# A change to a kernel

A Trainium2 kernel in Tile. Each change is traced through the code before it is run; then its result is given, and at the end why.

## The inputs

From the reference program:

~~~python
D_MODEL = 1024
BATCH = 1
SEQ = 1024
DEPTH = 1
PLE_DIM = 256
HEAD_DIM = 64
FOX_HEADS = 8
SB_HEADS = 8
FOX_WIDTH = FOX_HEADS * HEAD_DIM
SB_WIDTH = SB_HEADS * HEAD_DIM
D_FF = 2816
Q_BLOCK = 128
EPS = 1e-6
FORGET_BIAS_INIT = 2.0
IN_SIZES = (FOX_WIDTH, FOX_WIDTH, FOX_WIDTH, FOX_HEADS, SB_WIDTH, SB_WIDTH, SB_WIDTH, D_MODEL, D_MODEL)
IN_WIDTH = 3 * FOX_WIDTH + FOX_HEADS + 3 * SB_WIDTH + 2 * D_MODEL
kernel_name = "hybrid_fox_stickbreak_macaron_ple"
_drawn_inputs = setup_inputs
def setup_inputs(seed: int = 0) -> dict:
    key = jax.random.key(seed)
    ks = jax.random.split(key, 24)
    def w(k, shape, fan_in):
        return jax.random.normal(k, shape, jnp.float32) * (fan_in ** -0.5)
    def gain(k, shape):
        return 1.0 + 0.05 * jax.random.normal(k, shape, jnp.float32)
    L = DEPTH
    return {
        "x": jax.random.normal(ks[0], (BATCH, SEQ, D_MODEL), jnp.float32),
        "p": jax.random.normal(ks[1], (DEPTH, BATCH, SEQ, PLE_DIM), jnp.float32),
        "ffn1_norm": gain(ks[2], (L, D_MODEL)),
        "ffn1_w_gate": w(ks[3], (L, D_MODEL, D_FF), D_MODEL),
        "ffn1_w_up": w(ks[4], (L, D_MODEL, D_FF), D_MODEL),
        "ffn1_w_down": w(ks[5], (L, D_FF, D_MODEL), D_FF),
        "mix_norm": gain(ks[6], (L, D_MODEL)),
        "w_in": w(ks[7], (L, D_MODEL, IN_WIDTH), D_MODEL),
        "forget_bias": FORGET_BIAS_INIT + 0.1 * jax.random.normal(ks[8], (L, FOX_HEADS), jnp.float32),
        "q_norm": gain(ks[9], (L, HEAD_DIM)),
        "k_norm": gain(ks[10], (L, HEAD_DIM)),
        "w_branch_fox": w(ks[11], (L, FOX_WIDTH, D_MODEL), FOX_WIDTH),
        "w_branch_sb": w(ks[12], (L, SB_WIDTH, D_MODEL), SB_WIDTH),
        "w_out": w(ks[13], (L, D_MODEL, D_MODEL), D_MODEL),
        "ffn2_norm": gain(ks[14], (L, D_MODEL)),
        "ffn2_w_gate": w(ks[15], (L, D_MODEL, D_FF), D_MODEL),
        "ffn2_w_up": w(ks[16], (L, D_MODEL, D_FF), D_MODEL),
        "ffn2_w_down": w(ks[17], (L, D_FF, D_MODEL), D_FF),
        "ple_norm": gain(ks[18], (L, D_MODEL)),
        "w_ple_gate": w(ks[19], (L, D_MODEL, D_MODEL), D_MODEL),
        "w_ple_proj": w(ks[20], (L, PLE_DIM, D_MODEL), PLE_DIM),
    }
def setup_inputs(seed=0):
    import zlib
    import numpy as np
    out = dict(_drawn_inputs(seed))
    spreads = {}
    factors = {'ffn1_norm': 2.688,
     'forget_bias': 33.536,
     'q_norm': 7.221,
     'k_norm': 7.121,
     'ffn2_norm': 3.37,
     'ple_norm': 56.208}
    for name, (base, spread) in spreads.items():
        noise = np.random.default_rng([zlib.crc32(name.encode()), seed]).standard_normal(out[name].shape)
        drawn = base * np.exp(spread * noise) if base else spread * noise
        out[name] = __import__('jax').numpy.asarray(drawn.astype(out[name].dtype))
    for name, factor in factors.items():
        out[name] = (out[name] * factor).astype(out[name].dtype)
    return out
~~~

## The kernel

This version passes the check below. Parts that the changes do not touch are left out, as marked.

~~~python
from contextlib import ExitStack
from itertools import chain as seq, islice
import types
import concourse.bass as bass
import concourse.tile as tile
from concourse import mybir
from concourse._compat import with_exitstack
from concourse.masks import make_identity
F32 = mybir.dt.float32
F32R = mybir.dt.float32r
BF16 = mybir.dt.bfloat16
AF = mybir.ActivationFunctionType
# ... lines 13 to 15 left out
P = 128
S = 1024
D = 1024
FF = 2816
KD = D // P
NT = S // P
NF = FF // 256
# ... lines 23 to 44 left out
FIRST = (
    ("H", 3, "a"), ("H", 0, "v"), ("H", 4, "v"), ("H", 5, "a"), ("T",), ("L", 4), ("pl", 0, 1, "v"), ("H", 1, "a"), ("H", 2, "a"), ("L", 1), ("L", 3),
    ("c", 0, 0, 0), ("ph", 0, 2), ("c", 0, 0, 1), ("H", 7, "a"), ("L", 5), ("H", 6, "a"), ("pl", 0, 2, "g"), ("L", 7), ("c", 0, 0, 2), ("L", 0), ("q",
    0, "a"), ("L", 2), ("ph", 0, 5), ("q", 1, "a"), ("L", 6), ("ph", 0, 4), ("q", 2, "v"), ("pl", 0, 4, "v"), ("c", 0, 0, 3), ("s1", 1, "v"), ("pl",
    0, 5, "g"), ("q", 3, "a"), ("rs",), ("c", 0, 0, 4), ("c", 0, 0, 5), ("c", 1, 0, 0), ("ph", 1, 1), ("first", 2), ("c", 1, 0, 1), ("c", 1, 0, 2),
    ("first", 1), ("s2", 1, "v"), ("c", 1, 0, 3), ("row",), ("n", 0), ("first", 3), ("ph", 1, 2), ("pl", 1, 2, "g"), ("n", 1), ("c", 1, 0, 4), ("pl",
    1, 1, "g"), ("c", 1, 0, 5), ("high", "12", 1, 0), ("M", 1, 1), ("n", 2), ("first", 0), ("high", "12", 2, 0), ("high", "12", 0, 0), ("n", 3), ("n",
    4), ("n", 5), ("high", "12", 3, 0), ("low", "12", 0, 0), ("low", "12", 1, 0), ("high", 3, 0, 1), ("silu", 1, 0), ("silu", 0, 0), ("n", 6), ("ph",
    1, 5), ("n", 7), ("low", "12", 2, 0), ("ld", 2), ("low", "12", 3, 0), ("high", 3, 1, 1), ("low", 3, 0, 1), ("high", 3, 3, 1), ("diff", 0), ("ph",
    2, 1), ("diff", 2), ("high", 3, 2, 1), ("V", 1, 1), ("low", 3, 1, 1), ("low", 3, 2, 1), ("low", 3, 3, 1), ("high", 5, 0, 0), ("low", 5, 0, 0),
    ("diff", 1), ("high", 5, 1, 0), ("high", 5, 2, 0), ("pl", 2, 1, "v"), ("diff", 3), ("high", 5, 3, 0), ("M", 1, 2), ("low", 5, 1, 0), ("third", 0),
    ("low", 5, 2, 0), ("low", 5, 3, 0), ("c", 0, 1, 0), ("c", 0, 1, 1), ("third", 1), ("second", 0), ("V", 1, 2), ("c", 0, 1, 2), ("high", 6, 0, 1),
    ("third", 2), ("second", 1), ("c", 0, 1, 3), ("c", 0, 1, 4), ("ph", 2, 2), ("third", 3), ("c", 0, 1, 5), ("pl", 1, 5, "v"), ("low", 6, 0, 1),
    ("high", 6, 1, 1), ("silu", 0, 1), ("c", 1, 1, 0), ("ph", 1, 6), ("second", 2), ("s3", 1, "v"), ("c", 1, 1, 1), ("c", 1, 1, 2), ("c", 1, 1, 3),
    ("second", 3), ("pl", 2, 2, "v"), ("s1", 2, "v"), ("low", 6, 1, 1), ("high", 6, 2, 1), ("c", 1, 1, 4), ("high", 6, 3, 1), ("c", 1, 1, 5), ("M", 2,
    1), ("low", 6, 3, 1), ("silu", 1, 1), ("low", 6, 2, 1), ("high", 7, 3, 0), ("s2", 2, "v"), ("pl", 1, 6, "v"), ("M", 1, 5), ("V", 2, 1), ("high",
    7, 0, 0), ("ph", 2, 6), ("low", 7, 0, 0), ("ph", 1, 7), ("M", 2, 2), ("s3", 2, "v"), ("pl", 2, 6, "v"), ("gq",), ("high", 7, 1, 0), ("low", 7, 1,
    0), ("pl", 1, 7, "v"), ("d", 1), ("M", 1, 6), ("V", 1, 5), ("high", 7, 2, 0), ("low", 7, 2, 0), ("ph", 2, 5), ("low", 7, 3, 0), ("ph", 2, 7),
    ("V", 2, 2), ("M", 2, 6), ("s4", 1, "g"), ("d", 0), ("V", 1, 6), ("ph", 1, 3), ("pl", 2, 7, "v"), ("pl", 2, 5, "v"), ("V", 2, 6), ("fourth", 0),
    ("d", 2), ("M", 1, 7), ("M", 2, 5), ("V", 1, 7), ("ph", 1, 4), ("fourth", 1), ("fourth", 2), ("pl", 1, 4, "v"), ("high", 4, 0, 0), ("low", 4, 0,
    0), ("pl", 1, 3, "g"), ("M", 2, 7), ("V", 2, 5), ("ld", 3), ("high", 4, 1, 0), ("low", 4, 1, 0), ("p", 3, 1), ("V", 2, 7), ("M", 1, 3), ("d", 3),
# ... lines 66 to 75 stand in the diff
FQ, FK, FV, FL, SQ, SK, SV, GFOX, GSB = 0, 512, 1024, 1536, 1544, 2056, 2568, 3080, 4104
@with_exitstack
def tile_hybrid_decoder_layer(
    ctx: ExitStack,
    tc: tile.TileContext,
    x, x_rows, p, ffn1_norm, ffn1_w_gate, ffn1_w_up, ffn1_w_down, mix_norm, w_in, forget_bias,
    q_norm, k_norm, w_branch_fox, w_branch_sb, w_out, ffn2_norm, ffn2_w_gate, ffn2_w_up,
    ffn2_w_down, ple_norm, w_ple_gate, w_ple_proj, out,
):
    nc = tc.nc
    cp = ctx.enter_context(tc.tile_pool(name="const", bufs=1))
    st = ctx.enter_context(tc.tile_pool(name="stats", bufs=4))
    sb = ctx.enter_context(tc.tile_pool(name="sb", bufs=2))
    pp = ctx.enter_context(tc.tile_pool(name="pp", bufs=2, space=bass.MemoryType.PSUM))
    dp = ctx.enter_context(tc.tile_pool(name="dram", bufs=1, space=bass.MemoryType.DRAM))
# ... lines 91 to 94 left out
    def slot(tag, shape, dt=F32):
        pad = -shape[-1] % 16
        t = sb.tile([*shape[:-1], shape[-1] + pad], dt, tag=tag, bufs=BUFS[tag], name=nm(tag))
        return t[:, :, :shape[-1]] if pad else t
    def stat(shape, tag, bufs=4):
        return st.tile(shape, F32, tag=tag, bufs=bufs, name=nm(tag))
    ring = [0, 0, 0]
    def bank(tag):
        return pp.tile([P, 512], F32, tag=tag, bufs=PSUM[tag], name=nm("ps"))
    def ps1():
        ring[0] += 1
        return bank(("pt", "pf", "pt", "pf")[ring[0] % 4])
    def ps2():
        ring[1] += 1
        return bank(("sc", "sc", "sc", "av")[ring[1] % 4])
    last = {}
    manual = [False]
    def pe(ins):
        order("pe", ins)
# ... lines 114 to 118 left out
    def f(ap):
        return ap.bitcast(F32)
# ... lines 121 to 130 left out
    def split(hi, lo, src, eng_hi, eng_lo, ordered=False):
# ... lines 132 to 138 left out
    def wraw_load(pieces, nk, n, tag="RAW"):
        raw = slot(tag, [P, nk, n])
        c = 0
        for src in pieces:
# ... lines 143 to 146 left out
    def wsplit(raw, nk, n, tags=("WH", "WL"), eng_lo=nc.gpsimd):
        hi = whigh(raw, nk, n, tags[0])
        return hi, wlow(raw, hi, nk, n, tags[1], eng_lo)
    def whigh(raw, nk, n, tag):
        hi = slot(tag, [P, nk, n], F32R)
        order("wh", nc.scalar.copy(hi[:], raw[:]))
        return hi
    def wlow(raw, hi, nk, n, tag, eng_lo=nc.gpsimd):
        lo = slot(tag, [P, nk, n], F32R)
# ... lines 156 to 159 left out
        for part in parts:
# ... lines 161 to 184 left out
    ad = [dp.tile([NF, P, 7, 512], F32, name=f"hidden_{i}") for i in range(2)]
    def scratch():
        return {"t": [slot("PT", [P, 2, 512]) for _ in range(2)], "n": 0}
    def norm_begin(X, i, half, q, tags=("Q", "Q", "KH", "KH")):
        return {"x": X, "g": gains[:, i, :], "half": half, "q": q, "tags": tags, "w": {}}
    def norm_sq(N, k, eng=nc.gpsimd):
# ... lines 191 to 199 left out
        add = lambda eng: eng.tensor_add(N["acc"], N["acc"], d)
# ... lines 201 to 230 left out
    def norm_low(N, k, eng=nc.vector):
        B = N["B"][k // 4]
# ... lines 233 to 239 left out
        ps = bank("av")
# ... lines 241 to 256 left out
    def rows_high(N, k, dve=False):
        if dve:
            nc.vector.tensor_scalar(N["B"][k // 4][:, 0, k % 4, :], N["v"][k][:], N["g"][:, k:k + 1], None, ALU.mult)
# ... lines 260 to 262 left out
        nc.vector.scalar_tensor_tensor(N["B"][k // 4][:, 1, k % 4, :], N["v"][k][:], N["g"][:, k:k + 1], f(N["B"][k // 4][:, 0, k % 4, :]), ALU.mult, ALU.subtract)
# ... lines 264 to 271 left out
        ps = F.product(1, 1)
        F.evict(1, 1, ps)
        ps = F.product(1, 2)
# ... lines 275 to 301 left out
    def up_step(N, X, dst, F, i, t):
# ... lines 303 to 320 left out
        elif i == 6:
# ... lines 322 to 328 left out
            N[0]["adds"].append(norm_sq(N[1], t, None))
            for k in ((0, 1, 2), (3, 4), (5, 6), (7,))[t]:
                norm_low(N[0], k)
            if t == 3:
                for add in N[0].pop("adds"):
                    add()
    def up_first(N, F):
        F.load(2)
        F.prep(0, 5)
        F.prep(0, 4)
        F.plain(0, 0, (0, 1), False)
        norm_sum(N[1], bank("sc"))
        F.prep(1, 1)
        F.prep(1, 2)
        F.sums(1, nc.vector)
        F.silu(0, 0)
        F.prep(1, 5)
        F.plain(1, 0, (0,))
        norm_row(N[1], bank("av"))
        F.plain(1, 0, (1,), False)
        combos(F)
        F.silu(1, 0)
        products(F)
    def combos(F):
        F.a(0)
        F.b(0, nc.gpsimd)
        F.a(1)
        F.b(1, nc.gpsimd)
        F.a(2)
        F.b(2, nc.gpsimd)
        F.a(3)
        for k in range(3):
            F.b(k)
        F.b(3, nc.vector)
# ... lines 363 to 368 stand in the diff
        eng.tensor_add(s12[:, 0, :], g1[:, 1, :], g2[:, 1, :])
        eng.tensor_sub(s12[:, 1, :], s12[:, 0, :], g1[:, 0, :])
        eng.tensor_sub(s34[:, 0, :], g1[:, 0, :], g1[:, 1, :])
        eng.tensor_sub(s34[:, 1, :], g2[:, 0, :], s12[:, 1, :])
        nc.sync.dma_start(out[:, 3:5, :], s12[:])
        nc.sync.dma_start(out[:, 5:7, :], s34[:])
        return s12
    def make_down(wdown, hid, chunks, scale, sum_tags):
        D_ = {}
        OP = {}
        A_ = {}
# ... lines 380 to 383 left out
        def wd_block(c, k, dh, tags):
            out = []
            for (j0, j1), tag in zip(pairs(c), tags):
                t = slot(tag, [P, 2, 512])[:, 0:j1 - j0, :]
                nc.sync.dma_start(t, wdown[k][:, j0:j1, dh * 512:dh * 512 + 512])
                out.append(t)
            D_[c, k, dh] = out
        def wd_sub(o, a, b):
            for x_, y_, z_ in zip(o, a, b):
                nc.vector.tensor_sub(x_, y_, z_)
        def wd_sums(c, m):
            if m == 1:
                D_[c, "t1"] = [slot(sum_tags[0], [P, 2, 512])[:, 0:j1 - j0, :] for j0, j1 in pairs(c)]
                wd_sub(D_[c, "t1"], D_[c, 0, 1], D_[c, 0, 0])
            elif m == 2:
                D_[c, "t2"] = [slot(sum_tags[1], [P, 2, 512])[:, 0:j1 - j0, :] for j0, j1 in pairs(c)]
                wd_sub(D_[c, "t2"], D_[c, 1, 1], D_[c, "t1"])
            elif m == 3:
                wd_sub(D_[c, 0, 1], D_[c, 1, 1], D_[c, 0, 1])
            else:
                wd_sub(D_[c, 1, 0], D_[c, 1, 0], D_[c, "t2"])
        def load_hid(c, i, held=None):
            raw = A_[c, i] = []
# ... lines 407 to 415 left out
        def operand(c, i, which, k, src):
# ... lines 417 to 420 left out
            split(o[:, 0, k:k + n, :], o[:, 1, k:k + n, :], src, nc.scalar, nc.vector)
            return k + n
        def prep(c, i):
            wt = D_[c, *((0, 0), (1, 0), ("t2",), ("t1",), (1, 1), (0, 1), (1, 0))[i]]
            for which, src in ((1, wt), (0, A_.pop((c, i), ()))):
                k = 0
                for s in src:
                    k = operand(c, i, which, k, s)
            if c + 1 < len(chunks):
                if i == 3:
                    wd_block(c + 1, 0, 0, ("WH", "WH"))
                    wd_block(c + 1, 1, 0, (("RAW", "RAW"), ("WL", "WL"))[(c + 1) % 2])
                elif i == 5:
                    wd_block(c + 1, 0, 1, ("T", "T"))
                    wd_block(c + 1, 1, 1, ("T", "T"))
        def product(c, i, X):
            g = 0 if i in (0, 2, 5, 6) else 1
            fresh = i in (0, 1, 3)
            if fresh:
                groups[g] = [bank(t) for t in (("sc", "sc", "sc", "av"), ("pt", "pf", "pt", "pf"))[g]]
            act, wt = OP.pop((c, i))
            nk = chunks[c][1] - chunks[c][0]
            half, d = PR[i][2]
            def matmuls(t):
                n = 0
                for a, b in ((0, 0), (0, 1), (1, 0)):
                    for k in range(nk):
                        pe(nc.tensor.matmul(groups[g][t][:], wt[:, b, k, t * P:(t + 1) * P], act[:, a, k, :], start=(fresh and n == 0), stop=(i in (6, 1, 4) and n == 3 * nk - 1), skip_group_check=True))
                        n += 1
            def evict(t):
                xs = X[half][:, d * 4 + t, :]
                if scale == 1.0:
                    nc.vector.tensor_add(xs, groups[g][t][:], xs)
                else:
                    nc.vector.scalar_tensor_tensor(xs, groups[g][t][:], scale, xs, ALU.mult, ALU.add)
            return matmuls, evict
        def sums(c, i):
# ... lines 458 to 475 stand in the diff
                nc.sync.dma_start(W[n]["r"][kh][:], src(n)[:, 4 * kh:4 * kh + 4, :])
        def part(n, m):
            r = W[n]["r"]
            one, two = slice(0, P), slice(P, 256)
            if m == 6 or m == 5 and "s" in W[n]:
                return W[n]["s"][:, m - 5]
            return {1: r[0][:, :, one], 5: r[0][:, :, two], 7: r[0][:, :, two], 2: r[1][:, :, one], 3: r[1][:, :, one], 4: r[1][:, :, two]}[m]
        def chunk(f_, half, i):
            if i == 0:
                bank_of["plain", f_] = bank(("pt", "pf")[f_])
            ps = bank_of["plain", f_]
            terms = [(kh, a, b) for kh in (0, 1) for a, b in ((0, 0), (1, 0), (0, 1))]
            kh, a, b = (terms if f_ or half or not rows() else sorted(terms, key=lambda e: e[2]))[i]
            hl, rb = hls[0, ((1, 2), (5, 4))[f_][kh]], B[("12", 3)[kh]] if half else N[0]["B"][kh]
            for k in range(4):
                pe(nc.tensor.matmul(ps[:], hl[:, a, k, :], right(rb, b, k), start=(i == 0 and k == 0), stop=(i == 5 and k == 3)))
        def plain(f_, half, parts=(0, 1), out=True):
            for i in range(3 * parts[0], 3 * parts[-1] + 3):
                chunk(f_, half, i)
            if parts[-1] and out:
                silu(f_, half)
        def silu(f_, half):
            if 0 not in E:
                E[0] = [slot(t, [P, 2, 512]) for t in ("GF", "RN")]
            nc.scalar.activation(E[0][f_][:, half, :], bank_of.pop(("plain", f_))[:], first_fn)
            if first_done is not None and half:
                first_done(0, f_, E[0][f_])
        def sums(n, eng=nc.gpsimd, split_=False):
            sum_one(n, eng)
            sum_two(n, eng)
            if not split_:
                third_sum(n, eng)
        def sum_one(n, eng):
            a21 = part(n, 5)
            W[n]["s"] = slot(tags["sum"].get(n, "RAW"), [P, 2, 4, P])
            eng.tensor_add(part(n, 5), a21, part(n, 4))
        def sum_two(n, eng):
            eng.tensor_sub(part(n, 6), part(n, 5), part(n, 1))
        def third_sum(n, eng):
# ... lines 515 to 537 stand in the diff
                    load(n + 2)
                elif over is not None:
                    over(n + 2 - nm_)
        bank_of = {}
        def product(n, m, cols=slice(0, 512)):
            key = (n, {1: "b", 6: "b", 7: "b", 4: "b", 2: "a", 5: "d", 3: "d"}[m])
            if m in (1, 2, 5):
                bank_of[key] = bank({"b": "sc", "a": "pt", "d": "pf"}[key[1]])
            ps = bank_of[key]
            first, final = m in (1, 2, 5), m in (4, 2, 3)
            hl = hls[n, m]
            if cols.stop == 512:
                del hls[n, m]
            i = 0
            for a, b in ((0, 0), (0, 1), (1, 0)):
                for k in range(4):
                    pe(nc.tensor.matmul(ps[:, cols], hl[:, a, k, :], right(B[m], b, k)[:, cols], start=(first and i == 0), stop=(final and i == 11), skip_group_check=True))
                    i += 1
            return ps
        def home(m):
            tag = tags["B"][m]
            if isinstance(tag, str):
                return slot(tag, [P, 2, 4, 512], F32R)
            return [slot(x_, [P, 2, 512], F32R) for x_ in tag]
# ... lines 562 to 565 left out
        def rows():
            return "rows" in N[0]
        def cut(t, a, j):
            return t[:, a, j:j + 1, :]
        def pieces(m, a, j):
            t = B[m]
            if not isinstance(t, list):
                return [(slice(0, 4), cut(t, a, j))]
            return [(slice(0, 1), t[2 * a + j // 2][:, j % 2:j % 2 + 1, :])]
# ... lines 575 to 577 left out
        def low(m, j, src, eng=nc.vector):
# ... lines 579 to 592 left out
        def combo_a(j):
# ... lines 594 to 601 left out
        def combo_b(j, eng=None):
# ... lines 603 to 611 left out
        def combo_t(j):
# ... lines 613 to 617 left out
        def combo_l(j):
# ... lines 619 to 623 left out
        def combo_u(j):
# ... lines 625 to 628 left out
        def combo_s(j, m):
# ... lines 630 to 635 left out
        def combo_d(j):
            nc.vector.tensor_sub(w(j, 0), f(cut(B[2], 0, j)) if rows() else h0(j, 1), w(j, 1))
        def fourth(j):
            nc.vector.tensor_add(w(j, 0), w(j, 0), f(cut(B[2], 1, j)))
# ... lines 640 to 643 left out
        def piece(name, *args):
            if name == "n":
                norm_mul(N[1], *args)
            elif name == "high":
                m, j, i = args
                if m == 3 and 3 not in B or m == "12" and m not in B:
                    B[1], B[2] = N[0]["B"]
                at_home(m)
                high(m, j, diff(j) if m == 5 else w(j, i))
            elif name == "low":
# ... lines 654 to 657 left out
        def begin(s):
            if s == 0:
                sums(2, nc.vector, True)
                combo_s(0, 7)
            elif s == 1:
                for q in range(1, 4):
                    combo_s(q, 7)
            elif s == 2:
                last_sum(1, nc.vector)
                third_sum(2, nc.vector)
            elif s == 3:
                load(3)
            elif s == 7:
                last_sum(2, nc.vector)
            for j in range(4):
                if s == (2, 2, 3, 3)[j]:
# ... lines 674 to 686 stand in the diff
        U = make_up(N, lambda n: wsrc[n % 2][:, :, n // 2 * 256:n // 2 * 256 + 256], nm_, tags, AF.Silu)
        E = U.E
        def evict(n, m, ps):
            up, j = n % 2, n // 2
            if m == 1:
                E[n] = [slot(t, [P, 2, 512]) for t in tags.get("E", {}).get(n, (("GF", "RN"), ("Y", "Y"))[up])]
            e1, e2 = E[n]
            if m == 1:
                nc.scalar.copy(e1[:, 0, :], ps[:])
            elif m == 6:
                nc.scalar.copy(e1[:, 1, :], ps[:])
            elif m == 7:
                nc.scalar.copy(e2[:, 1, :], ps[:])
                nc.vector.tensor_add(e2[:, 1, :], e2[:, 1, :], U.bank_of[n, "d"][:])
            elif m == 2:
                nc.vector.tensor_add(e1[:, 0, :], e1[:, 0, :], ps[:])
            elif m == 3:
                nc.vector.tensor_add(e1[:, 1, :], e1[:, 1, :], ps[:])
            if not up:
                if m == 7:
                    nc.scalar.activation(e2[:, 1, :], e2[:, 1, :], AF.Silu)
                elif m == 4:
                    nc.scalar.activation(e2[:, 0, :], ps[:], AF.Silu)
                elif m == 3:
                    nc.scalar.activation(e1[:], e1[:], AF.Silu)
                return
            g1, g2 = E[n - 1]
            if m == 7:
                nc.vector.tensor_mul(g2[:, 1, :], g2[:, 1, :], e2[:, 1, :])
            elif m == 4:
                nc.vector.tensor_mul(g2[:, 0, :], g2[:, 0, :], ps[:])
                nc.sync.dma_start(hid[j, :, 1:3, :], g2[:])
            elif m == 3:
                nc.vector.tensor_mul(g1[:], g1[:], e1[:])
                nc.sync.dma_start(hid[j, :, 0, :], g1[:, 0, :])
        def hidden_sums(n, tags):
            j = n // 2
            block_sums(hid[j], *E[n - 1], tags)
            del E[n], E[n - 1]
        down = make_down(wdown, hid, [(0, 4), (4, 7), (7, 11)], 0.5, ("Y", "PT"))
        manual[0] = True
        with tc.manual_schedule():
            U.evict = evict
            U.hidden_sums = lambda n: hidden_sums(n, ("PT", "PT"))
            done = entry(U) or 0
# ... lines 732 to 739 stand in the diff
                    hidden_sums(n, ("PT", "PT"))
                if s + LA < len(seqn):
                    if seqn[s + LA] == (nm_ - 2, 3):
                        down.wd_block(0, 0, 0, ("WH", "WH"))
                        down.load_hid(0, 0)
                if (n, m) == (nm_ - 1, 7):
                    down.wd_block(0, 1, 0, ("RAW", "RAW"))
                    down.load_hid(0, 1)
                    down.prep(0, 0)
                elif (n, m) == (nm_ - 1, 3):
                    down.wd_block(0, 0, 1, ("T", "T"))
                    down.wd_block(0, 1, 1, ("T", "T"))
            down.load_hid(0, 2)
            X = [slot("X", [P, KD, 512]) for _ in range(2)][::-1]
# ... lines 754 to 758 left out
            steps = [(c, i) for c in range(len(down.chunks)) for i in range(7)]
            for s, (c, i) in enumerate(steps):
                if s and s + 2 < len(steps):
                    down.load_hid(*steps[s + 2])
                if s != 1 and s + 1 < len(steps):
                    down.prep(*steps[s + 1])
                matmuls, evict_down = down.product(c, i, X)
                if s == 1:
                    load_resid(1)
                if s == 0:
# ... lines 769 to 772 left out
                    hidden_sums(nm_ - 1, ("KH", "KL"))
                    down.prep(0, 2)
# ... lines 775 to 818 left out
    def weights(cell, ahead=2):
# ... lines 820 to 829 left out
    def v_units(col, extra, cell, new_bank=fill_bank):
        n = 256 + extra
        add_load(cell, lambda: mix_nat([(col, col + n)], NAT))
        def unit(t):
# ... lines 834 to 839 left out
            src = ps[:, :256].rearrange("p (h d) -> p h d", h=4)
# ... lines 841 to 844 left out
    def fox_qk_units(pair, cell, tags=NAT, sq_tag="PT", new_bank=fill_bank):
        add_load(cell, lambda: mix_nat([(FQ + pair * P, FQ + pair * P + P), (FK + pair * P, FK + pair * P + P)], tags))
        def unit(t):
# ... lines 848 to 855 left out
            src = ps[:, :256].rearrange("p (s h d) -> p s h d", s=2, h=2)
# ... lines 857 to 869 left out
    def fill_stacks(stacks, ps, cs, gain=None):
        Q, KH, KL = stacks
# ... lines 872 to 878 left out
        for dst, src in ((Q[a, cs], KH[a, cs]), (Q[b, cs], KL[a, cs]), (KH[a, cs], KH[b, cs]), (KL[a, cs], KL[b, cs])):
# ... lines 880 to 975 left out
    def forget_sums(run):
        to = slot("GF", [P, 2, P])
# ... lines 978 to 980 left out
        ps = [bank("sc"), bank("sc")]
# ... lines 982 to 999 left out
    pend, late = [], []
# ... lines 1001 to 1003 left out
    def scores(step, fill):
        step["pr"] = []
        Q, KH, KL = step["st"]["st"]
        fox = step["fox"]
        def row(i):
# ... lines 1009 to 1011 left out
            T = slot("T", [P, S])
            if fox:
# ... lines 1014 to 1017 left out
                nm_ = 0
            else:
                G = slot(("GF", "RN")[i % 2], [P, S])
# ... lines 1021 to 1038 left out
            else:
                nc.gpsimd.affine_select(T[:, d0:n], T[:, d0:n], [[-1, P]], ALU.is_ge, 0.0, base=-1, channel_multiplier=1)
                def part(kp, T=T, G=G, n=n, d0=d0):
                    c0 = kp * 256
                    c1 = min(c0 + 256, n)
                    z0 = max(c0, 1)
                    if c1 == n:
                        z1 = max(d0, 1)
                        g = G[:, z1:n][:, ::-1]
                        scan(g, g, mask_sb[:, z1 - d0:P][:, ::-1], 1.0, ALU.mult, ALU.max)
                        if z0 < d0:
                            g = G[:, z0:d0][:, ::-1]
                            scan(g, g, g, G[:, d0:d0 + 1], ALU.mult, ALU.bypass)
                        c1 = n - 1
                    else:
                        g = G[:, z0:c1][:, ::-1]
                        scan(g, g, g, G[:, c1:c1 + 1], ALU.mult, ALU.bypass)
                    nc.gpsimd.tensor_mul(T[:, c0:c1], T[:, c0:c1], G[:, c0 + 1:c1 + 1])
# ... lines 1057 to 1069 left out
    def apply(step, fill):
# ... lines 1071 to 1073 left out
        av = bank("av")
        pts = {}
        def transposes(kpair):
# ... lines 1077 to 1084 left out
            pt = slot("PT", [P, 2, 512], F32R)
# ... lines 1086 to 1094 left out
        def values(kpair):
            pt = pts[kpair]
# ... lines 1097 to 1134 left out
        def add():
            ins = nc.vector.tensor_add(ys, av[0:HD, :256], ys)
            if not step["fox"]:
                order("dve", ins)
            if hh == 1 and c % 2 and not step["last"]:
                if step["fox"]:
                    late.append(parts)
                else:
                    parts()
        def parts():
            cs = slice(c // 2 * 512, c // 2 * 512 + 512)
            hi = slot("PT", [P, 512], F32R)
# ... lines 1147 to 1156 left out
    NG = 6
    def mix_start():
# ... lines 1159 to 1165 left out
        N, Xs = [], []
# ... lines 1167 to 1171 left out
        cycle = ("WL", "WL", "WL", "Q", "Q", "PT")
        hl = ["WL", "WL", "WL", "KL"] + ["PT"] * 4 + ["WL", "WL", "WL", "PT"]
# ... lines 1174 to 1177 left out
        E = F.E
        def evict(n, m, ps):
            if m == 1:
                E[n] = [slot(t, [P, 2, 512]) for t in ("GF", "RN")]
            e1, e2 = E[n]
            if m == 1:
                nc.scalar.copy(e1[:, 0, :], ps[:])
            elif m == 6:
                nc.scalar.copy(e1[:, 1, :], ps[:])
            elif m == 7:
                nc.scalar.copy(e2[:, 1, :], ps[:])
                nc.vector.tensor_add(e2[:, 1, :], e2[:, 1, :], F.bank_of[n, "d"][:])
                nc.scalar.activation(e2[:, 1, :], e2[:, 1, :], AF.Sigmoid)
            elif m == 2:
                nc.vector.tensor_add(e1[:, 0, :], e1[:, 0, :], ps[:])
            elif m == 3:
                nc.vector.tensor_add(e1[:, 1, :], e1[:, 1, :], ps[:])
                nc.scalar.activation(e1[:], e1[:], AF.Sigmoid)
                gate_out(n, 0, e1)
            elif m == 4:
                nc.scalar.activation(e2[:, 0, :], ps[:], AF.Sigmoid)
                gate_out(n, 1, e2)
        F.evict = evict
        def begin(i, X):
# ... lines 1202 to 1204 left out
        def end():
            up_first(N, F)
            seqn = up_order(NG)
            L = len(seqn)
# ... lines 1209 to 1225 left out
        return types.SimpleNamespace(begin=begin, step=lambda i, t: up_step(N, Xs, xd, F, i, t), end=end)
    def attention():
# ... lines 1228 to 1251 left out
        p0, p1 = p_units(0, pT, any_bank), p_units(1, pT, any_bank)
        wk = slot("KL", [P, 6, NT * NH])
        sums = forget_logs(wk)
# ... lines 1255 to 1294 left out
        for h, part in enumerate(fill):
            own = f[h] if h < 7 else (s8, s9, s10, s11, s12, s13, s14, s15)[h - 7] if h < 15 else part
            due.append(1 + max(queue.index(u[1]) for u in own))
        state = [0, 0, 0]
        def finish(units, steps=1e9):
# ... lines 1300 to 1307 left out
        for h in range(16):
# ... lines 1309 to 1315 left out
            for c in range(4):
# ... lines 1317 to 1320 left out
                rows = scores(step, take)
                turns = apply(prev.pop(0), take) if len(prev) == 2 else iter(())
# ... lines 1323 to 1338 left out
    A = []
# ... lines 1340 to 1371 left out
    N = []
    xs = x[0].rearrange("(k p) n -> k p n", p=P)
    gqk = cp.tile([P, 1], F32, name="gqk")
    def first_entry(F):
        X = [slot("X", [P, 4, D]) for _ in range(2)]
# ... lines 1377 to 1408 left out
        nc.sync.dma_start(gqk[HD:P, :], k_norm[0].unsqueeze(1))
        lowers, banks_of = {}, {}
        def turns(t, ks):
            rows_turn(N[0], t, ks)
# ... lines 1413 to 1415 left out
        def row():
            norm_row(N[1], bank("av"))
        def scale():
            rs = N[1]["r"] = stat([P, 4], "rs")
            nc.gpsimd.tensor_scalar(ss[:], ss[:], EPS, None, ALU.add)
            nc.gpsimd.tensor_tensor(rs[:], ss[:], mhalf[:, 0:4], ALU.pow)
        def prep_high(n, m):
            lowers[n, m] = F.prep(n, m, True)
        def prep_low(n, m, eng):
            lowers.pop((n, m))(eng)
        def product(n, m):
            banks_of[n, m] = F.product(n, m)
        def evict(n, m):
            F.evict(n, m, banks_of.pop((n, m)))
        def gains_qk():
            nc.gpsimd.tensor_scalar(gqk[0:HD, :], gqk[0:HD, :], HD ** -0.5, None, ALU.mult)
        calls = {"T": last_turn, "row": row, "rs": scale, "ph": prep_high, "pl": prep_low, "p": F.prep, "M": product, "V": evict, "q": square,
                 "H": lambda k, e=nc.scalar: rows_high(N[0], k, e is nc.vector), "L": lambda k: rows_low(N[0], k), "c": F.chunk, "silu": F.silu, "ld": F.load, "gq": gains_qk,
                 "hs": F.hidden_sums, "s1": F.sum_one, "s2": F.sum_two, "s3": F.third_sum, "s4": F.last_sum}
        for t in range(3):
            rows_stat(N[0], t)
            rows_turn(N[0], t, range(7))
        rows_stat(N[0], 3)
        prep_high(0, 1)
        rows_turn(N[0], 3, range(7))
        for name, *args in FIRST:
            args = [{"v": nc.vector, "g": nc.gpsimd, "a": nc.scalar}.get(e, e) for e in args]
            if name in calls:
                calls[name](*args)
# ... lines 1445 to 1451 stand in the diff
    xm = dp.tile([KD, P, S], F32, name="x_mix")
    xe = out[0].rearrange("(k p) n -> k p n", p=P)
    for m in range(5, KD):
        w = wload([kp(w_branch_fox[0])[:, :, m * P:(m + 1) * P]], 4, P)
        A.append(slot(("RN", "Q", "KH")[m - 5], [P, S]))
        for half in range(2):
            ps = bank(("sc", "sc", "sc", "pf", "pt", "pf")[2 * (m - 5) + half])
            run(branch_steps(ps, 0, m, half, w))
            gated(A[m][:, half * 512:half * 512 + 512], ps, 0, m, half)
    oproj = make_down(w_out[0].rearrange("(j k p) n -> k p j n", k=2, p=P), od, [(0, 4)], 1.0, ("WH", "PT"))
    Xm = [slot("X", [P, KD, 512]) for _ in range(2)][::-1]
    gs = {}
    def load_gate(m):
        gs[m] = slot(("T", "T", "T", "T", "KL", "Q", "T", "T")[m], [P, 2, 512])
# ... lines 1466 to 1470 left out
    for m in range(KD):
# ... lines 1472 to 1479 left out
        elif m == 6:
            oproj.prep(0, 0)
        elif m == 7:
# ... lines 1483 to 1495 left out
    N = []
    def second_entry(F):
# ... lines 1498 to 1504 left out
        for i in range(7):
# ... lines 1506 to 1509 left out
            matmuls, evict = oproj.product(0, i, Xm)
# ... lines 1511 to 1527 left out
    def ple_start():
        N, Xs, T = [], [], {}
# ... lines 1530 to 1539 left out
        def finish(n, i, h=slice(0, 2), cols=slice(0, 512), add_in_dma=True):
            e = E[n][i][:, h, cols]
            dst = xe[2 * n + i].rearrange("p (h n) -> p h n", h=2)[:, h, cols]
# ... lines 1543 to 1550 left out
        E = F.E
# ... lines 1552 to 1555 left out
        def evict(n, m, ps):
            if m == 1:
                E[n] = [slot(t, [P, 2, 512]) for t in ({2: ("Y", "Y"), 3: ("KH", "KH")}.get(n, ("GF", "RN")))]
            e1, e2 = E[n]
            if m == 1:
                nc.scalar.copy(e1[:, 0, :], ps[:])
            elif m == 6:
                nc.scalar.copy(e1[:, 1, :], ps[:])
            elif m == 7:
                nc.scalar.copy(e2[:, 1, :], ps[:])
                nc.vector.tensor_add(e2[:, 1, :], e2[:, 1, :], F.bank_of[n, "d"][:])
                sigmoid(e2[:, 1, :], e2[:, 1, :])
            elif m == 2:
                nc.vector.tensor_add(e1[:, 0, :], e1[:, 0, :], ps[:])
                if n == 3:
                    sigmoid(e1[:, 0, :], e1[:, 0, :])
            elif m == 3:
                nc.vector.tensor_add(e1[:, 1, :], e1[:, 1, :], ps[:])
                hs = h1 if n == 3 else slice(0, 2)
                sigmoid(e1[:, hs], e1[:, hs])
            elif m == 4:
                sigmoid(e2[:, 0, :], ps[:])
        F.evict = evict
        late = (slice(0, 512), False)
        AT = {5: [(fetch_two, "RAW")], 6: [(finish, 0, 0), (fetch, 1, 0, "Q"), (fetch, 1, 1, "WH"), (fetch, 2, 1, "T")],
              8: [(finish, 0, 1), (fetch, 2, 0, "T"), (fetch, 3, 0, "Q"), (fetch, 3, 1, "KL")], 10: [(finish, 1, 0), (fetch, 3, 1, "Q", True), (finish, 2, 1, h1)], 11: [(finish, 1, 1)],
              12: [(finish, 2, 0)], 13: [(finish, 3, 0, h0)], 16: [(finish, 3, 1, h1, *late), (finish, 2, 1, h0, *late)], 17: [(finish, 3, 0, h1, *late)]}
        def begin(i, X):
# ... lines 1584 to 1586 left out
        def end():
            fetch(0, 0, "T")
            fetch(0, 1, "T")
            up_first(N, F)
            seqn = up_order(4)
            seqn[11], seqn[16] = seqn[16], seqn[11]
            for s, (n, m) in enumerate(seqn[:-1]):
                evict(n, m, F.product(n, m))
                F.begin(s)
                if s + 4 < len(seqn):
                    F.prep(*seqn[s + 4])
                while sig:
                    sig.pop(0)()
                for fn, *args in AT.get(s, ()):
                    fn(*args)
            ps = F.product(3, 4)
            for cols in (slice(0, 256), slice(256, 512)):
# ... lines 1604 to 1610 stand in the diff
_OUTS = [((1, 1024, 1024), "float32")]
def kernel(**inputs):
    import numpy as _np
    import concourse.bacc as _bacc
    import concourse.tile as _tile
    from concourse import mybir as _mybir
    from concourse.bass_utils import run_bass_kernel_spmd as _run
    nc = _bacc.Bacc("TRN2", target_bir_lowering=False, num_devices=1, dynamic_dma_scratch_size=1024)
    arrays, args = {}, []
    for name in _INS:
# ... lines 1621 to 1623 left out
        elif name in ("ffn1_norm", "mix_norm", "ffn2_norm", "ple_norm"):
# ... lines 1625 to 1627 left out
        args.append(nc.dram_tensor(f"in_{name}_dram", a.shape, _mybir.dt.from_np(a.dtype), kind="ExternalInput").ap())
    for i, (shape, dtype) in enumerate(_OUTS):
        dt = _mybir.dt.from_np(_np.dtype(dtype))
        args.append(nc.dram_tensor(f"out_{i}_dram", shape, dt, kind="ExternalOutput").ap())
# ... lines 1632 to 1636 left out
~~~

## The check

Each version is built for the chip and then run in the instruction-level simulator with its race detector on. The run must end, and the outputs must be finite and agree with the reference within bounds. A version can fail by a data race, a semaphore race, a deadlock, NaN or inf, wrong values, a read of memory that it has not written, or a refusal by the build. The simulator fills memory that was never written with NaN and refuses most reads of bytes that still belong to an earlier tile. Tile gives a tile its slot at its first write; tiles of one tag take their slots in the order in which the code first writes them, while other ready work may be reordered; a deadlock over slots is found when the kernel is built.

## Change 1, to the kernel above

~~~diff
--- before.py
+++ after.py
@@ -66,10 +66,10 @@
     ("fourth", 3), ("high", 4, 2, 0), ("low", 4, 2, 0), ("p", 3, 2), ("M", 3, 1), ("s4", 2, "v"), ("high", 4, 3, 0), ("V", 1, 3), ("ph", 2, 4),
     ("low", 4, 3, 0), ("M", 3, 2), ("M", 1, 4), ("p", 2, 3), ("pl", 2, 4, "v"), ("V", 3, 1), ("V", 3, 2), ("p", 3, 6), ("p", 3, 5), ("V", 1, 4), ("M",
     2, 4), ("V", 2, 4), ("M", 2, 3), ("p", 3, 7), ("V", 2, 3), ("hs", 1), ("M", 3, 6), ("V", 3, 6), ("p", 4, 1), ("M", 3, 5), ("M", 3, 7), ("V", 3,
-    5), ("M", 4, 1), ("p", 3, 4), ("V", 3, 7), ("p", 4, 2), ("V", 4, 1), ("p", 3, 3), ("p", 4, 6), ("M", 3, 4), ("p", 4, 5), ("p", 4, 7), ("M", 4, 2),
-    ("M", 3, 3), ("V", 3, 4), ("V", 4, 2), ("p", 5, 1), ("V", 3, 3), ("hs", 3),
+    5), ("M", 4, 1), ("p", 3, 4), ("V", 3, 7), ("V", 4, 1), ("p", 3, 3), ("p", 4, 6), ("M", 3, 4), ("p", 4, 5), ("p", 4, 7), ("M", 3, 3), ("V", 3, 4),
+    ("p", 5, 1), ("V", 3, 3), ("hs", 3),
 )
-FIRST_STEPS = 21
+FIRST_STEPS = 20
 PSUM = {"sc": 3, "pt": 2, "av": 1, "pf": 2}
 BUFS = {"X": 2, "H": 4, "RAW": 2, "WH": 3, "WL": 3, "T": 6, "GF": 2, "RN": 2,
         "Q": 2, "KH": 2, "KL": 2, "Y": 2, "PT": 4}
@@ -363,6 +363,7 @@
         F.b(3)
     HOMES = {"12": ("T",) * 4, 3: "H", 5: "X", 6: "H", 7: ("T",) * 4, 4: "X"}
     UP_TAGS = {"raw": {0: ("GF", "RN"), 1: ("WH", "WH"), 2: ("RAW", "RAW"), 3: ("WH", "WH"), 4: ("KH", "KL")}, "sum": {1: "WH", 2: "KL", 3: "KL"}, "hl": ("WL", "WL", "WL", "KL") + ("PT",) * 4 + ("WL", "WL", "WL", "PT"), "B": HOMES}
+    DEEP2 = {"deep": 4, "store": 15}
     PR = ((0, 0, (0, 0)), (1, 1, (0, 0)), (4, 2, (0, 1)), (3, 3, (1, 1)), (6, 4, (0, 1)), (5, 5, (1, 1)), (2, 6, (1, 0)))
     def block_sums(out, g1, g2, tags, eng=nc.gpsimd):
         s12, s34 = (slot(t, [P, 2, 512]) for t in tags)
@@ -458,18 +459,25 @@
             if c and i < 2 or i in (3, 4):
                 wd_sums(c, (1, 2, None, 3, 4)[i])
         return types.SimpleNamespace(sums=sums, wd_block=wd_block, wd_sums=wd_sums, load_hid=load_hid, operand=operand, prep=prep, product=product, chunks=chunks)
-    def up_order(nm_, rows=False):
+    def up_order(nm_, rows=False, deep=None):
         seqn = [(2, 1), (1, 5), (2, 2), (1, 6), (2, 6), (1, 7), (2, 5), (2, 7), (1, 3), (1, 4)]
         if rows:
             seqn[-1:] = [(3, 1), (3, 2), (1, 4), (2, 4), (2, 3), (3, 6), (3, 5), (3, 7)]
         for n in range(4 if rows else 3, nm_ - 1):
-            seqn += [(n, 1), (n - 1, 4), (n, 2), (n - 1, 3), (n, 6), (n, 5), (n, 7)]
+            two = [] if deep and n >= deep else [(n, 2)]
+            if two or n % 2 == 0:
+                seqn += [(n, 1), (n - 1, 4), *two, (n - 1, 3), (n, 6), (n, 5), (n, 7)]
+            else:
+                seqn += [(n, 1), (n - 1, 4), (n, "d1"), (n, 6), (n, "d2"), (n - 1, 3), (n, "d3"), (n, 5), (n, 7)]
         n = nm_ - 1
+        if deep:
+            return seqn + [(n, 1), (n - 1, 4), (n, "d1"), (n, 6), (n, "d2"), (n, 5), (n, "d3"), (n, 7), (n - 1, 3), (n, 3), (n, 4)]
         return seqn + [(n, 1), (n - 1, 4), (n, 2), (n, 6), (n, 5), (n, 7), (n - 1, 3), (n, 3), (n, 4)]
     def make_up(N, src, nm_, tags, first_fn, first_done=None, over=None):
         B = {}
         W, hls, E = {}, {}, {}
         turns = {"hl": 0}
+        deep = tags.get("deep")
         def load(n):
             W[n] = {"r": [slot(t, [P, 4, 256]) for t in tags["raw"].get(n, (("WH", "WH"), ("KH", "KL"))[n % 2])]}
             for kh in range(2):
@@ -515,23 +523,111 @@
             eng.tensor_sub(part(n, 7), part(n, 1), part(n, 7))
         def last_sum(n, eng=nc.gpsimd):
             eng.tensor_sub(part(n, 2), part(n, 2), part(n, 6))
+        def next_hl():
+            k = turns["hl"]
+            turns["hl"] += 1
+            tag = tags["hl"][k] if k < len(tags["hl"]) else tags.get("cycle", ("WL", "WL", "WL", "Q", "Q", "PT"))[k % 6]
+            return slot(tag, [P, 2, 4, P], F32R)
+        def deep_store(s):
+            if s == 0:
+                B["deep"] = [slot(t, [P, 2, 2, 256], F32R) for t in ("T", "T", "PT")]
+            A, T = B[2], B["deep"]
+            at = {"11": (slice(0, 2), slice(0, 256)), "12": (slice(0, 2), slice(256, 512)), "21": (slice(2, 4), slice(0, 256)), "22": (slice(2, 4), slice(256, 512))}
+            q = lambda b, a: f(A[:, b, at[a][0], at[a][1]])
+            to = [[T[i][:, b] for b in range(2)] for i in range(3)] + [[A[:, b, at["12"][0], at["12"][1]] for b in range(2)]]
+            t1, t2, t3, t4 = (f(o[1]) for o in to)
+            v = nc.vector
+            ops = [lambda: v.tensor_sub(t1, q(0, "12"), q(0, "11")), lambda: v.tensor_add(t1, t1, q(1, "12")), lambda: v.tensor_sub(t1, t1, q(1, "11")),
+                   lambda: v.tensor_sub(t2, q(0, "22"), t1), lambda: v.tensor_add(t2, t2, q(1, "22")),
+                   lambda: v.tensor_sub(t3, q(0, "22"), q(0, "12")), lambda: v.tensor_add(t3, t3, q(1, "22")), lambda: v.tensor_sub(t3, t3, q(1, "12")),
+                   lambda: v.tensor_sub(t4, q(0, "21"), t2), lambda: v.tensor_add(t4, t4, q(1, "21"))]
+            cut_ = [lambda o=o, t=t: (nc.scalar.copy(o[0], t), v.tensor_sub(o[1], t, f(o[0]))) for o, t in zip(to, (t1, t2, t3, t4))]
+            steps = [ops[0:2], ops[2:4], ops[4:6], [ops[6], cut_[0]], [ops[7], ops[8]], [ops[9], cut_[1]], [cut_[2]], [cut_[3]]]
+            for op in steps[s]:
+                op()
+        def deep_sums(n):
+            g, u = part(n - 1, 2), part(n, 2)
+            D = W[n]["d"] = slot("KL", [P, 4, 2, P])
+            e = nc.gpsimd
+            e.tensor_add(D[:, 0], u[:, 0:2], u[:, 2:4])
+            e.tensor_sub(D[:, 1], D[:, 0], g[:, 0:2])
+            e.tensor_sub(D[:, 2], g[:, 0:2], u[:, 0:2])
+            e.tensor_sub(D[:, 3], g[:, 2:4], D[:, 1])
+        def deep_split(n, src, k):
+            hl = next_hl()
+            nc.scalar.copy(hl[:, 0, 0:k], src)
+            nc.vector.tensor_sub(hl[:, 1, 0:k], src, f(hl[:, 0, 0:k]))
+            return hl
+        def deep_prep(n, m):
+            g, u = part(n - 1, 2), part(n, 2)
+            h = hls.setdefault((n, "d"), {})
+            if m == "d1":
+                h["L"] = deep_split(n, g, 4)
+                h["S"] = deep_split(n, W[n]["d"][:, 0:2].rearrange("p s k n -> p (s k) n"), 4)
+            elif m == "d2":
+                last_sum(n - 1)
+                h["Z"] = deep_split(n, W[n]["d"][:, 2:4].rearrange("p s k n -> p (s k) n"), 4)
+            else:
+                h["R"] = deep_split(n, u[:, 2:4], 2)
+                last_sum(n)
+        def deep_product(n, m):
+            h = hls[n, "d"]
+            A, T = B[2], B["deep"]
+            k01, k23, t0, t1 = slice(0, 2), slice(2, 4), slice(0, 256), slice(256, 512)
+            def sub(ps, hl, o, rhs, start, stop):
+                i = 0
+                for a, b in ((0, 0), (0, 1), (1, 0)):
+                    for k in range(2):
+                        pe(nc.tensor.matmul(ps[:, 0:256], hl[:, a, o + k, :], rhs(b, k), start=(start and i == 0), stop=(stop and i == 5), skip_group_check=True))
+                        i += 1
+            block = lambda ks, ts: lambda b, k: A[:, b, ks.start + k, ts]
+            own = lambda i: lambda b, k: T[i][:, b, k, :]
+            eg, eu = E[n - 1][0], E[n][0]
+            def add(dst, ps):
+                nc.vector.tensor_add(dst, dst, ps[:, 0:256])
+            if m == "d1":
+                b, a, d = bank("av"), bank("pt"), bank("pt")
+                h["b"], h["d"] = b, d
+                sub(b, h["L"], 0, block(k01, t0), True, False)
+                add(eg[:, 0, t0], b)
+                sub(a, h["L"], 2, block(k23, t0), True, True)
+                add(eg[:, 0, t0], a)
+                sub(d, h["S"], 0, own(0), True, False)
+                add(eu[:, 0, t1], d)
+            elif m == "d2":
+                b, d = h["b"], h["d"]
+                sub(b, h["S"], 2, own(1), False, False)
+                add(eg[:, 0, t1], b)
+                sub(d, h["Z"], 2, block(k23, t1), False, True)
+                add(eg[:, 0, t1], d)
+            else:
+                b, a = h["b"], bank("pt")
+                sub(b, h["Z"], 0, own(2), False, True)
+                sub(a, h["R"], 0, block(k01, t1), True, True)
+                both = eu[:, 0, :].rearrange("p (t n) -> p t n", t=2)
+                nc.vector.tensor_add(both, both, b[:, 0:256].unsqueeze(1).broadcast_to([P, 2, 256]))
+                add(eu[:, 0, t0], a)
+                del hls[n, "d"]
         def prep(n, m, apart=False, eng=nc.vector):
             late = n == 3 and (rows() or nm_ == 4)
+            in_deep = deep is not None and n >= deep
+            if m in ("d1", "d2", "d3"):
+                deep_prep(n, m)
+                return
             if m == (6 if late else 2 if n == 3 else 1) and n > 2:
                 sums(n, nc.vector if n == 3 else nc.gpsimd)
                 if late:
                     last_sum(n, nc.vector)
-            k = turns["hl"]
-            turns["hl"] += 1
-            tag = tags["hl"][k] if k < len(tags["hl"]) else tags.get("cycle", ("WL", "WL", "WL", "Q", "Q", "PT"))[k % 6]
-            hl = hls[n, m] = slot(tag, [P, 2, 4, P], F32R)
+                if in_deep and n % 2:
+                    deep_sums(n)
+            hl = hls[n, m] = next_hl()
             src = part(n, m)
             nc.scalar.copy(hl[:, 0], src)
             lower = lambda eng=eng: eng.tensor_sub(hl[:, 1], src, f(hl[:, 0]))
             if apart:
                 return lower
             lower()
-            if m == 2 and n > 2 and not late:
+            if m == 2 and n > 2 and not late and not in_deep:
                 last_sum(n)
             if m == 3 and n > 1:
                 if n + 2 < nm_:
@@ -674,13 +770,13 @@
                     combo_d(j)
                 if s == 4 + j:
                     combo_e(j)
-        return types.SimpleNamespace(part=part, weights=W, piece=piece, chunk=chunk, third_sum=third_sum, sum_one=sum_one, sum_two=sum_two, a=combo_a, b=combo_b, t=combo_t, l=combo_l, u=combo_u, s=combo_s, load=load, prep=prep, sums=sums, last_sum=last_sum, plain=plain, silu=silu, product=product, begin=begin, E=E, B=B, bank_of=bank_of)
+        return types.SimpleNamespace(part=part, weights=W, piece=piece, chunk=chunk, deep_store=deep_store, deep_product=deep_product, third_sum=third_sum, sum_one=sum_one, sum_two=sum_two, a=combo_a, b=combo_b, t=combo_t, l=combo_l, u=combo_u, s=combo_s, load=load, prep=prep, sums=sums, last_sum=last_sum, plain=plain, silu=silu, product=product, begin=begin, E=E, B=B, bank_of=bank_of)
     def ffn(N, wg, wu, wd, resid, hid, tags, entry, tail):
         wsrc = [kp(w[0]) for w in (wg, wu)]
         wdown = wd[0].rearrange("(j k p) n -> k p j n", k=2, p=P)
         LA = 4
         nm_ = 2 * NF
-        seqn = up_order(nm_, "w" in tags)
+        seqn = up_order(nm_, "w" in tags, tags.get("deep"))
         ahead = list(seqn)
         if "w" in tags:
             ahead[9:12] = ahead[11:12] + ahead[9:11]
@@ -732,8 +828,13 @@
             for s, (n, m) in enumerate(seqn):
                 if s < done:
                     continue
-                evict(n, m, U.product(n, m))
+                if m in ("d1", "d2", "d3"):
+                    U.deep_product(n, m)
+                else:
+                    evict(n, m, U.product(n, m))
                 U.begin(s)
+                if 0 <= s - tags["store"] < 8:
+                    U.deep_store(s - tags["store"])
                 if s + LA < len(seqn):
                     U.prep(*ahead[s + LA])
                 if n % 2 and m == (4 if n == 1 else 3) and n < nm_ - 1:
@@ -1445,7 +1546,7 @@
             else:
                 F.piece(name, *args)
         return FIRST_STEPS
-    tags = {"raw": {1: ("KH", "KL")}, "sum": {}, "w": ("Q", "Q", "KH", "KL"), "E": {3: ("T", "T")}, "hl": ("WL", "WL", "WL", "WH") + ("PT",) * 4 + ("WL", "WL", "WL", "PT", "WL", "WL", "WL", "WH", "Q", "PT"), "B": {"12": "X", 3: ("T",) * 4, 5: "H", 6: "H", 7: "X", 4: "X"}}
+    tags = {"raw": {1: ("KH", "KL")}, "sum": {}, "w": ("Q", "Q", "KH", "KL"), "E": {3: ("T", "T")}, "hl": ("WL", "WL", "WL", "WH") + ("PT",) * 4 + ("WL", "WL", "WL", "PT", "WL", "WL", "WL", "WH", "Q", "PT"), "B": {"12": "X", 3: ("T",) * 4, 5: "H", 6: "H", 7: "X", 4: "X"}, "deep": 4, "store": 20}
     ffn(N, ffn1_w_gate, ffn1_w_up, ffn1_w_down, xs, ad[0], tags, first_entry, mix_start())
     attention()
     od = dp.tile([4, P, 7, 512], F32, name="branch_sums")
@@ -1604,7 +1705,7 @@
                 nc.scalar.activation(E[3][1][:, 0, cols], ps[:, cols], AF.Sigmoid)
                 finish(3, 1, h0, cols, False)
         return types.SimpleNamespace(begin=begin, step=lambda i, t: up_step(N, Xs, xe, F, i, t), end=end)
-    ffn(N, ffn2_w_gate, ffn2_w_up, ffn2_w_down, xm, ad[1], UP_TAGS, second_entry, ple_start())
+    ffn(N, ffn2_w_gate, ffn2_w_up, ffn2_w_down, xm, ad[1], {**UP_TAGS, **DEEP2}, second_entry, ple_start())
 _INS = ["x", "x_rows", "p", "ffn1_norm", "ffn1_w_gate", "ffn1_w_up", "ffn1_w_down", "mix_norm", "w_in",
         "forget_bias", "q_norm", "k_norm", "w_branch_fox", "w_branch_sb", "w_out", "ffn2_norm",
         "ffn2_w_gate", "ffn2_w_up", "ffn2_w_down", "ple_norm", "w_ple_gate", "w_ple_proj"]
~~~

### Trace

1. Hunks, in order.
 - `FIRST` loses `("p",4,2)`, `("M",4,2)` and `("V",4,2)`; `FIRST_STEPS` goes from 21 to 20.
 - `DEEP2 = {"deep": 4, "store": 15}` is added.
 - `up_order` drops `(n, 2)` for n >= 4 and adds `d1`, `d2`, `d3` on odd n.
 - `make_up` gains `deep`, `next_hl`, `deep_store` (tags T, T, PT; rewrites a quarter of B[2]), `deep_sums` (one new KL tile), `deep_split`, `deep_prep` and `deep_product` (banks av, pt, pt). `prep` calls `deep_sums` and skips the old `last_sum` when deep.
 - The namespace exports the two new functions. `ffn` dispatches on them and calls `deep_store`.
 - The first layer's tags gain deep 4, store 20. The second layer gets `{**UP_TAGS, **DEEP2}`.

2. FIRST against the new order (first layer, rows true). The initial ten entries become 9 + 8 = 17. For n=4, `two` is empty, so indices 17 to 22 are (4,1), (3,4), (3,3), (4,6), (4,5), (4,7). Steps 0 to 19 are done in FIRST, ending with (4,1), (3,4), (3,3), which matches `("M",4,1)`, `("M",3,4)`, `("M",3,3)`. With LA = 4, indices 20 to 23 must already be prepared: (4,6), (4,5), (4,7), (5,1). FIRST prepares exactly these. The 20 is consistent.

3. Algebra. Let g = A11, A12 and u = A21, A22 over k halves, with B cut into token halves. `deep_sums` gives D0 = A21+A22, D1 = D0-A11, D2 = A11-A21, D3 = A12-D1. `deep_store` gives t1 = B12-B11, t2 = B22-t1, t3 = B22-B12, t4 = B21-t2.
 - d1: bank b = A11·B11 is added to eg t0, a = A12·B21 to eg t0, d = D0·t1 to eu t1.
 - d2: b += D1·t2, added to eg t1; d becomes A chain of D0·t1 with D3·B22 accumulated, also added to eg t1.
 - d3: b += D2·t3, added to both eu halves; a = A22·t4, added to eu t0.
 These are the four Winograd outputs. t4 overwrites the B12 quarter, whose B12 values no deep product reads. The algebra closes.

4. Does `last_sum` spoil an operand early? Part 2 and part 3 share `r[1][:, :, one]`. `deep_sums` runs in `prep(n,1)`. d1 splits g, then d2 calls `last_sum(n - 1)`, and (n-1,3) follows d2 in the order. d3 splits `u[:, 2:4]` before `last_sum(n)`. (n,3) comes later. The order closes it.

5. Does the store overwrite B[2] while an ordinary m=2 product still needs it? In the second layer n=3 occupies indices 10 to 16, with (3,2) at 12; the store begins at 15. In the first layer (3,2) is at 10 and the store begins at 20. Both products are earlier in the code, so the write is tracked as a later access to that tile. The first d1 of the second layer: n=4 fills 17 to 22, then (5,1) 23, (4,4) 24, (5,d1) 25; the store ends at 22. In the first layer the store ends at 27, and (5,d1) is also at 25. Does d1 then read unfinished values there? Store step s runs at loop index 20+s. By 24, steps 0 to 4 have run; d1 needs T[0], whose `cut_[0]` is in `steps[3]` at 23. d2 at index 27 is issued before `deep_store(7)`, and needs T[1], whose `cut_[1]` is in `steps[5]` at 25. d3 at 29 needs T[2] (index 26) and t4 (index 27). The quarter B12 is not read by d1 or d2. All producers precede their readers.

6. PSUM. b holds the single `av` bank from d1 to d3, and a and d hold the two `pt` banks. The (n,6) and (n-1,3) products between use keys b and d, so `sc` and `pf`. The a of d3 waits for d1's a, whose `add` comes earlier. Each start is on a freshly taken bank, so it meets no other open group in that bank; the Trainium skill's PSUM page says a starting matmul clears bits over the whole bank. No conflict here.

7. The new KL tile. `W[n]["d"] = slot("KL", [P, 4, 2, P])` takes a slot of a tag with `BUFS["KL"]` = 2. Which KL tiles are live when it is first written?
 - First layer, n=5: `tags["raw"]` names only n=1, so raw(4) is ("WH","WH") and raw(5) is ("KH","KL"). raw(3)'s KL tile is past its last read once (3,4) and (3,3) are prepared. One KL slot is held by raw(5), and D(5) can have the other. It fits.
 - First layer, n=7: raw(7) is loaded inside `prep(5,3)`, after d2's split of D(5) and after (5,4) and (5,3) have been prepared. Both older slots become free. It fits.

8. The same question in the second layer. `UP_TAGS["raw"]` contains `4: ("KH", "KL")`, and `{**UP_TAGS, **DEEP2}` leaves it in place.
 - `prep(2,3)` calls `load(4)`, so `W[4]["r"][1]` is a KL tile.
 - `prep(3,3)`, at index 19, calls `load(5)`. n=5 is absent from the dictionary, so it takes `(("WH","WH"),("KH","KL"))[1]`, and `W[5]["r"][1]` is a KL tile too.
 - `prep(5,1)`, for index 23, then calls `deep_sums(5)`, whose D is a third KL tile.

9. Can one of the two slots be released before D(5)'s first write? The first write is `e.tensor_add(D[:, 0], u[:, 0:2], u[:, 2:4])`, where u = `part(5, 2)` lies in `W[5]["r"][1]`. The second is `e.tensor_sub(D[:, 1], D[:, 0], g[:, 0:2])`, where g = `part(4, 2)` lies in `W[4]["r"][1]`.
 raw(5)'s KL tile is therefore read by the very instruction that needs a slot. raw(4)'s KL tile is read by the instruction after it, which reads D itself, and later by `deep_split(n, g, 4)`, `last_sum(4)` and `prep(4,3)`. Neither tile can be released until D(5) has a slot, and D(5) has no slot until one is released. Older KL users (the sums of 2 and 3, an early `hl`) do not help, because both slots are already needed by raw(4) and raw(5).

10. Can reordering avoid it? raw(4) and raw(5) are written before D(5) in code order, and tiles of one tag are first written in that order. D(5)'s write also depends on the data of raw(5). No order gives three live tiles two slots. In the kernel before the change only raw(4) and raw(5) overlapped here, because `"sum"` for n=4 and 5 falls back to RAW, so two slots sufficed.

11. Remaining places. T: the second layer's m=7 home takes four, and deep takes two, for six of six. PT: the deep tile keeps one of four, leaving three to rotate. The `d` operands are SBUF for GpSimd, and PSUM is read by VectorE with one PSUM input each, so engine access is legal.

12. Weighing. The algebra, the first layer's order and the banks hold. The second layer has a circular wait on KL at n=5, certain on every schedule and met when the build allocates slots, before any simulation. The forecast is a deadlock found at the build.

Verdict before the run: it deadlocks (chance of passing: 4 in 100).

### Result

The version deadlocked.

~~~text
DeadlockException: Deadlock detected!
Tile KL_2243_15217 (needed by I-15218, InstTensorTensor from kernel.py::552) is waiting for a slot of tag 'KL' of pool 'sb' (bufs=2); all of that tag's slots are held by KL_2216_15010, KL_2235_15132.
If the tiles on a line above must be live at the same time, raise bufs= for their tag or give some of them another tag.
  line 1733, in kernel: with _tile.TileContext(nc) as tc:
~~~

## Why change 1 failed

Another version passed the same check. Against the failing version (the hunks that bear on the fault; 3 others are left out):

~~~diff
--- before.py
+++ after.py
@@ -363,7 +363,7 @@
         F.b(3)
     HOMES = {"12": ("T",) * 4, 3: "H", 5: "X", 6: "H", 7: ("T",) * 4, 4: "X"}
     UP_TAGS = {"raw": {0: ("GF", "RN"), 1: ("WH", "WH"), 2: ("RAW", "RAW"), 3: ("WH", "WH"), 4: ("KH", "KL")}, "sum": {1: "WH", 2: "KL", 3: "KL"}, "hl": ("WL", "WL", "WL", "KL") + ("PT",) * 4 + ("WL", "WL", "WL", "PT"), "B": HOMES}
-    DEEP2 = {"deep": 4, "store": 15}
+    DEEP2 = {"deep": 4, "store": 11, "dsum": {5: "WH"}}
     PR = ((0, 0, (0, 0)), (1, 1, (0, 0)), (4, 2, (0, 1)), (3, 3, (1, 1)), (6, 4, (0, 1)), (5, 5, (1, 1)), (2, 6, (1, 0)))
     def block_sums(out, g1, g2, tags, eng=nc.gpsimd):
         s12, s34 = (slot(t, [P, 2, 512]) for t in tags)
@@ -530,24 +530,42 @@
             return slot(tag, [P, 2, 4, P], F32R)
         def deep_store(s):
             if s == 0:
-                B["deep"] = [slot(t, [P, 2, 2, 256], F32R) for t in ("T", "T", "PT")]
+                B["deep"] = [slot(t, [P, 2, 2, 256], F32R) for t in ("T", "T")]
+                B["tmp"] = slot("WH", [P, 2, 2, 256])
+            elif s == 4:
+                B["deep"].append(slot("PT", [P, 2, 2, 256], F32R))
             A, T = B[2], B["deep"]
             at = {"11": (slice(0, 2), slice(0, 256)), "12": (slice(0, 2), slice(256, 512)), "21": (slice(2, 4), slice(0, 256)), "22": (slice(2, 4), slice(256, 512))}
-            q = lambda b, a: f(A[:, b, at[a][0], at[a][1]])
-            to = [[T[i][:, b] for b in range(2)] for i in range(3)] + [[A[:, b, at["12"][0], at["12"][1]] for b in range(2)]]
-            t1, t2, t3, t4 = (f(o[1]) for o in to)
-            v = nc.vector
-            ops = [lambda: v.tensor_sub(t1, q(0, "12"), q(0, "11")), lambda: v.tensor_add(t1, t1, q(1, "12")), lambda: v.tensor_sub(t1, t1, q(1, "11")),
-                   lambda: v.tensor_sub(t2, q(0, "22"), t1), lambda: v.tensor_add(t2, t2, q(1, "22")),
-                   lambda: v.tensor_sub(t3, q(0, "22"), q(0, "12")), lambda: v.tensor_add(t3, t3, q(1, "22")), lambda: v.tensor_sub(t3, t3, q(1, "12")),
-                   lambda: v.tensor_sub(t4, q(0, "21"), t2), lambda: v.tensor_add(t4, t4, q(1, "21"))]
-            cut_ = [lambda o=o, t=t: (nc.scalar.copy(o[0], t), v.tensor_sub(o[1], t, f(o[0]))) for o, t in zip(to, (t1, t2, t3, t4))]
-            steps = [ops[0:2], ops[2:4], ops[4:6], [ops[6], cut_[0]], [ops[7], ops[8]], [ops[9], cut_[1]], [cut_[2]], [cut_[3]]]
-            for op in steps[s]:
-                op()
+            p1, p2 = (B["tmp"][:, i] for i in range(2))
+            def make(op, dst, hi, x_, lows):
+                op(dst, f(A[:, 0, at[hi][0], at[hi][1]]), x_)
+                for sub_, lo in lows:
+                    (nc.vector.tensor_sub if sub_ else nc.vector.tensor_add)(dst, dst, f(A[:, 1, at[lo][0], at[lo][1]]))
+            def divide(src, hi, lo):
+                nc.scalar.copy(hi, src)
+                nc.vector.tensor_sub(lo, src, f(hi))
+            high_of = lambda a: f(A[:, 0, at[a][0], at[a][1]])
+            sub_ = nc.vector.tensor_sub
+            if s == 0:
+                make(sub_, p1, "12", high_of("11"), ((False, "12"), (True, "11")))
+            elif s == 1:
+                make(sub_, p2, "22", p1, ((False, "22"),))
+            elif s == 2:
+                divide(p1, T[0][:, 0], T[0][:, 1])
+                divide(p2, T[1][:, 0], T[1][:, 1])
+            elif s == 3:
+                make(sub_, p1, "22", high_of("12"), ((False, "22"), (True, "12")))
+            elif s == 4:
+                make(sub_, p2, "21", p2, ((False, "21"),))
+            elif s == 5:
+                divide(p1, T[2][:, 0], T[2][:, 1])
+            else:
+                a = at["12"]
+                divide(p2, A[:, 0, a[0], a[1]], A[:, 1, a[0], a[1]])
+                del B["tmp"]
         def deep_sums(n):
             g, u = part(n - 1, 2), part(n, 2)
-            D = W[n]["d"] = slot("KL", [P, 4, 2, P])
+            D = W[n]["d"] = slot(tags.get("dsum", {}).get(n, "KL"), [P, 4, 2, P])
             e = nc.gpsimd
             e.tensor_add(D[:, 0], u[:, 0:2], u[:, 2:4])
             e.tensor_sub(D[:, 1], D[:, 0], g[:, 0:2])
~~~

`D = W[n]["d"] = slot("KL", [P, 4, 2, P])` adds a KL tile while `BUFS["KL"]` is 2. The message puts the waiting tile at kernel.py::552, which counts to `e.tensor_add(D[:, 0], u[:, 0:2], u[:, 2:4])`.

It does not say what the two holders carry. Likely they are the second halves of raw(4) and raw(5) in the second layer: `UP_TAGS["raw"]` gives 4 `("KH", "KL")`, and n=5 falls to the same pair by default. `u` is read from raw(5) by the waiting add itself. `g`, read from raw(4), is needed by the next subtraction, by `deep_split(n, g, 4)` and by `last_sum(n - 1)`. Both holders can be released only after D has a slot: three live tiles, two slots. The rule, that a tile takes its slot at first write and a cycle stops the build, is stated with the check and shown by the message.

Before the change KL had only raw(4) and raw(5) here, since sums 4 and 5 use RAW.

The repair's `"dsum": {5: "WH"}` and `slot(tags.get("dsum", {}).get(n, "KL"), [P, 4, 2, P])` move D(5) to WH, with three slots. That is a cure: the cycle no longer exists. D(7) stays in KL, where raw(6) is in `("WH", "WH")`.

On a chip. The build stops while the instructions are being ordered, so no program exists and nothing reaches a chip.

The trace in hindsight. Steps 8 to 10 decided it: raw(4), raw(5) and D(5) all in KL, with the first write of D reading raw(5) and the next instruction reading raw(4). Recounted for the second layer: (3,3) stands at index 19 and (5,1) at 23, so their preps run at loop trips 15 and 19, raw(5) before D(5). The result settles the wait, its tag and its slot count; which layer and which n is likely, since the message names neither. Not run for this version: the algebra of step 3, the store timing of step 5, the banks of step 6 and the T and PT counts of step 11. Step 7's fit in the first layer rests on users of the `"w"` tags that are left out.

To carry over. When a new tile is given a shared tag, list per layer the tiles of that tag that its first write and the following instructions still read, including dictionary overrides such as `4: ("KH", "KL")`, and compare the count with `BUFS`.
